# A change to a kernel

A Trainium2 kernel in raw Bass. Each change is traced through the code before it is run; then its result is given, and at the end why.

## The inputs

From the reference program:

~~~python
D_MODEL = 1024
BATCH = 1
SEQ = 1024
DEPTH = 2
GRID_W = 64
CTX_LEN = 256
HEAD_DIM = 64
ROPE_THETA = 10000.0
EPS = 1e-6
ATTN_SCALE = HEAD_DIM ** -0.5
Q_BLOCK = 128
ATT_WIDTH = D_MODEL // 2
ATT_HEADS = ATT_WIDTH // HEAD_DIM
ATT_KV_HEADS = ATT_HEADS // 4
ATT_GROUP = ATT_HEADS // ATT_KV_HEADS
ATT_KV_WIDTH = ATT_KV_HEADS * HEAD_DIM
POOL_WINDOWS = (2, 4, 8, 16)
POOL_WIDTH = D_MODEL // 4
POOL_GROUP_DIM = POOL_WIDTH // len(POOL_WINDOWS)
NA_WIDTH = D_MODEL // 4
NA_HEADS = NA_WIDTH // HEAD_DIM
NA_KH_MAX = 8
NA_KW = 16
MIX_WIDTH = ATT_WIDTH + POOL_WIDTH + NA_WIDTH
IN_SPLITS = (ATT_WIDTH, ATT_KV_WIDTH, ATT_KV_WIDTH, ATT_WIDTH,
             POOL_WIDTH, POOL_WIDTH,
             NA_WIDTH, NA_WIDTH, NA_WIDTH, NA_WIDTH)
IN_OFFSETS = tuple(int(o) for o in np.cumsum((0,) + IN_SPLITS))
IN_WIDTH = IN_OFFSETS[-1]
SPLIT_POINTS = IN_OFFSETS[1:-1]
DEPTH_2 = 1
CHUNK = 64
PLE_DIM = 256
FOX_HEADS = 8
FOX_HEAD_DIM = 64
RWKV_HEADS = 8
DECAY_LORA = 64
def setup_inputs(seed=0):
    out = dict(first_inputs(seed))
    for name, value in second_inputs(seed + 1).items():
        if name != "x":
            out[name + "_2"] = value
    return out
def setup_inputs(seed=0):
    import zlib
    import numpy as np
    out = dict(_drawn_inputs(seed))
    spreads = {}
    factors = {'att_q_gain': 8.0,
     'att_k_gain': 8.0,
     'pool_scale': 3.705,
     'na_q_gain': 8.0,
     'na_k_gain': 8.0,
     'na_rpb': 8.0,
     'k_k_2': 3.84,
     'gn_g_2': 4.255,
     'gn_b_2': 22.029,
     'g_ple_2': 200.0,
     'g_ffn_2': 3.304,
     'conv_b_2': 3.218,
     'p_2': 8.0,
     'w_ple_gate_2': 8.0,
     'w_ple_up_2': 8.0}
    for name, (base, spread) in spreads.items():
        noise = np.random.default_rng([zlib.crc32(name.encode()), seed]).standard_normal(out[name].shape)
        drawn = base * np.exp(spread * noise) if base else spread * noise
        out[name] = __import__('jax').numpy.asarray(drawn.astype(out[name].dtype))
    for name, factor in factors.items():
        out[name] = (out[name] * factor).astype(out[name].dtype)
    return out
~~~

## The kernel

This version passes the check below. Parts that the changes do not touch are left out, as marked.

~~~python
from contextlib import ExitStack
import concourse.bass as bass
import numpy as np
from concourse import mybir
ACT = mybir.ActivationFunctionType
ALU = mybir.AluOpType
AX_X = mybir.AxisListType.X
F32 = mybir.dt.float32
F32R = mybir.dt.float32r
P = 128
D = 1024
KD = D // P
SEQ = 1024
CTX = 256
TOK = SEQ + CTX
HD = 64
GRID_W = 64
ROWS = SEQ // GRID_W
DEPTH = 2
BANK = 512
NEG = -1e30
# ... lines 22 to 28 stand in the diff
RPB_ROW = 2 * GRID_W - 1
CHUNK = 64
D_FF = 2816
FF_TILES = D_FF // P
FF_PART = 8
FOX_TILES = 4
C_LOW = 32
R_TILES = 4
R_ALL = 3 * R_TILES + 2
R_HEADS = 2 * R_TILES
N_CHUNKS = SEQ // CHUNK
LEVELS = 6
GN_EPS = 64e-5
DECAY_RATE = float(np.exp(-0.5))
def constants():
    ident = np.eye(P, dtype=np.float32)
# ... lines 45 to 56 left out
    inv = np.zeros((P, 2, TOK), np.float32)
# ... lines 58 to 69 left out
    i, tt = np.arange(P)[:, None], np.arange(P)[None]
    same = (i // CHUNK) == (tt // CHUNK)
    strict = (same & (i < tt)).astype(np.float32)
    incl = (same & (i <= tt)).astype(np.float32)
    levels = []
# ... lines 75 to 79 left out
    heads = FOX_TILES * 2
    minus_row = np.zeros((P, heads * P), np.float32)
    for part in (0, C_LOW):
        minus_row[part:part + heads] = np.kron(-np.eye(heads), np.ones((1, P)))
    pick = np.zeros((P, NORM_TILES, 2 * NORM_TILES), np.float32)
    spread = np.zeros((2 * NORM_TILES, NORM_TILES, P), np.float32)
    for tile in range(NORM_TILES):
        for h in range(2):
            pick[h * HD:(h + 1) * HD, tile, 2 * tile + h] = 1.0 / HD
            spread[2 * tile + h, tile, h * HD:(h + 1) * HD] = 1.0
    running = np.ones((P, SEQ), np.float32)
    running[:, ::CHUNK] = 0.0
    return {
        "c_minus_row": minus_row, "c_running": running, "c_pick": pick, "c_spread": spread,
# ... lines 94 to 100 stand in the diff
        self.eng, self.sem, self.n = eng, sem, 0
    def done(self, ins):
        self.n = self.n + 1
        ins.then_inc(self.sem, 1)
        self.eng.wait_ge(self.sem, self.n)
class Program:
    def __init__(self, nc, ins, out, stack):
        self.nc, self.ins, self.out, self.stack = nc, ins, out, stack
        self.acc = stack.enter_context(nc.psum_tensor("acc", [P, 2, 3 * BANK], F32))
        self.aux = stack.enter_context(nc.psum_tensor("aux", [P, 2, BANK], F32))
        self.names = 0
        self.semaphores = []
    def sbuf(self, st, name, shape, dtype=F32, side="left"):
        self.names += 1
        return st.enter_context(self.nc.sbuf_tensor(f"{name}_{self.names}", shape, dtype, side=side))
    def pair(self, st, name, shape, side="left"):
        return (self.sbuf(st, name + "_hi", shape, F32R, side), self.sbuf(st, name + "_lo", shape, F32R, side))
    def sem(self, name):
        self.names += 1
        self.semaphores.append(self.nc.alloc_semaphore(f"{name}_{self.names}"))
        return self.semaphores[-1]
# ... lines 122 to 125 left out
def weight_tiles(w, col0=0):
    return lambda t: w[bass.ds(t + col0 // P, 1)].rearrange("t p k n -> p (t k) n")
def load(pg, pairs):
    loaded = pg.sem("operands_loaded")
    with pg.nc.Block() as block:
        @block.sync
        def _(sp):
            for dst, src in pairs:
                sp.dma_start(dst, src).then_inc(loaded, 16)
# ... lines 135 to 137 left out
class Weights:
    def __init__(self, pg, st, nk):
# ... lines 140 to 142 left out
        self.loaded = [pg.sem("weights_loaded") for _ in range(2)]
        self.rounded, self.parted = pg.sem("weights_rounded"), pg.sem("weights_parted")
        self.first_rounded = pg.sem("first_weights_rounded")
def stream_weights(sp, tile_of, w, n):
    with sp.Fori(0, n // 2) as i:
        for b in range(2):
            sp.wait_ge(w.parted, 2 * i + b + 1)
            sp.dma_start(w.raw[:, b], tile_of(2 * i + b)).then_inc(w.loaded[b], 16)
def part_first(nc, dve, w):
    dve.sem_inc(w.parted, 2)
# ... lines 153 to 168 left out
def multiply(nc, pe, w, rhs, acc, chunks, nk, acc_ready, acc_free, n, turns=1):
    hi, lo = rhs
    pe.sem_inc(acc_ready, 2)
# ... lines 172 to 184 left out
def flat(ap):
    return ap.rearrange("p a n -> p (a n)")
def gemm_store(pg, w_of, n, rhs, z, chunks, nk=KD, func=None):
    nc = pg.nc
    width = chunks[-1][0] + chunks[-1][1]
    with ExitStack() as st:
        w = Weights(pg, st, nk)
        acc_ready, acc_free = pg.sem("acc_ready"), pg.sem("acc_free")
        with nc.Block() as block:
# ... lines 194 to 206 left out
            def _(act):
                act.sem_inc(acc_free, 2)
# ... lines 209 to 213 left out
def gemm_gate(pg, w_of, n, rhs, y, y0, chunks, func=ACT.Silu):
# ... lines 215 to 219 left out
        acc_ready, acc_free = pg.sem("acc_ready"), pg.sem("acc_free")
# ... lines 221 to 248 left out
def gemm_residual(pg, w_of, n, rhs, x, parts, nk, store=None):
# ... lines 250 to 253 left out
        acc_ready, acc_free, stored = pg.sem("acc_ready"), pg.sem("acc_free"), pg.sem("stored")
# ... lines 255 to 285 left out
def feature_norm(pg, cn, x, h, width, parts):
    nc = pg.nc
    chunks = [c for c in BOTH if c[0] < width]
    with ExitStack() as st:
# ... lines 290 to 298 left out
        with nc.Block() as block:
            @block.scalar
            def _(act):
# ... lines 302 to 308 left out
                for k in range(KD):
                    act.wait_ge(scaled, len(parts) * (k + 1))
                    for c0, cw, a, shift in parts:
                        cols = slice(c0, c0 + cw)
                        nc.scalar.activation(hi[:, k, cols], u[:, k % 2, cols], ACT.Identity,
                                             bias=0.0 if shift is None else shift(k)).then_inc(rounded, 1)
# ... lines 315 to 348 left out
def part_tiles(pg, tiles, dst, loads=()):
# ... lines 350 to 352 left out
    loaded = pg.sem("operands_loaded")
# ... lines 354 to 372 left out
    nc, I = pg.nc, pg.ins
    chunks = [c for c in BOTH if c[0] < width]
    n = len(jobs)
    heads = 2 * n
# ... lines 377 to 383 left out
        loaded, sq_ready, sq_used = pg.sem("operands_loaded"), pg.sem("squares_ready"), pg.sem("squares_used")
        rms_ready, inverted, spread_ready, normed = pg.sem("rms_ready"), pg.sem("inverted"), pg.sem("spread_ready"), pg.sem("normed")
        rot_ready, rot_used, level_ready, done = pg.sem("rot_ready"), pg.sem("rot_used"), pg.sem("level_ready"), pg.sem("done")
# ... lines 387 to 466 left out
    turned, copied = pg.sem("turned"), pg.sem("copied")
# ... lines 468 to 474 left out
                    mm = nc.tensor.transpose(pg.aux[:, g % 2, j * P:(j + 1) * P], tile, cn["ident"][:])
# ... lines 476 to 483 left out
    turned, rounded, parted = pg.sem("turned"), pg.sem("rounded"), pg.sem("parted")
# ... lines 485 to 494 left out
                    mm = nc.tensor.transpose(pg.aux[:, j % 2, i * P:(i + 1) * P], tile, cn["ident"][:])
# ... lines 496 to 510 left out
        self.v_hi, self.v_lo, self.bias = v_hi, v_lo, bias
        self.out_rows, self.sum_rows = (slice(HD, P), slice(0, HD)) if ones_first else (slice(0, HD), slice(HD, P))
def softmax_attention(pg, cn, heads, q_cols, mask=None):
# ... lines 514 to 518 left out
        for q0, qn, tiles in head.blocks:
# ... lines 520 to 527 left out
        count, more, done = first_exp[h + 1] - first_exp[h], len(heads[h + 1].maxima) if h + 1 < n else 0, 0
# ... lines 529 to 544 left out
    with ExitStack() as st:
# ... lines 546 to 551 left out
        cleared, q_rounded, q_parted = pg.sem("cleared"), pg.sem("q_rounded"), pg.sem("q_parted")
        k_rounded, k_parted = pg.sem("k_rounded"), pg.sem("k_parted")
        max_scored, max_done = pg.sem("max_scored"), pg.sem("max_done")
        row_made, row_copied = pg.sem("row_made"), pg.sem("row_copied")
        scored, exp_done, p_parted = pg.sem("scored"), pg.sem("exp_done"), pg.sem("p_parted")
        added, out_copied, inverted = pg.sem("added"), pg.sem("out_copied"), [pg.sem("inverted") for _ in range(2)]
        divided, own = pg.sem("divided"), pg.sem("dve_step")
# ... lines 559 to 567 left out
        with nc.Block() as block:
# ... lines 569 to 636 left out
            def _(act):
                def copy_out(blk):
                    first, last, h, q0, qn = blocks[blk]
# ... lines 640 to 646 left out
                for kind, j, *i in order:
# ... lines 648 to 650 left out
                    elif kind == "exp":
                        h, blk, t, q0, qn, skip, masked = exps[j]
                        bias = heads[h].bias(t) if heads[h].bias else 0.0
# ... lines 654 to 663 left out
            def _(dve):
# ... lines 665 to 690 left out
                def invert(blk, piece):
                    first, last, h, q0, qn = blocks[blk]
# ... lines 693 to 713 left out
            def _(pool):
# ... lines 715 to 722 left out
                def divide(blk):
                    first, last, h, q0, qn = blocks[blk]
# ... lines 725 to 735 left out
def part_keys(pg, k, twice, rest):
    nc = pg.nc
    n = k.shape[0] // HD
    rounded, parted, cleared = pg.sem("rounded"), pg.sem("parted"), pg.sem("cleared")
# ... lines 740 to 758 left out
    done = pg.sem("middles_set")
# ... lines 760 to 771 left out
def attention(pg, cn, units, groups, cols, tiles, span):
# ... lines 773 to 775 left out
    for g, (u0, count, dst) in enumerate(groups):
# ... lines 777 to 780 left out
    with ExitStack() as st:
# ... lines 782 to 789 left out
        turned, turn_copied = pg.sem("turned"), pg.sem("turn_copied")
        out_ready, out_copied, own = pg.sem("out_ready"), pg.sem("out_copied"), pg.sem("dve_step")
        with nc.Block() as block:
            @block.tensor
            def _(pe):
# ... lines 795 to 804 left out
                def turn_group(v, i):
# ... lines 806 to 813 left out
                    mm.then_inc(turned, 1)
                def values(g):
                    u0, count, dst = groups[g]
# ... lines 817 to 838 left out
            def _(dve):
                step = Counter(dve, own)
                def copy_turn(v, i):
# ... lines 842 to 844 left out
                    dve.wait_ge(turned, first_turn[v] + i + 1)
# ... lines 846 to 871 left out
            def _(act):
                for u in range(n + 2):
                    v = u - 2
                    if u < n:
                        width = units[u][1]
                        act.wait_ge(max_ready, u + 1)
                        if v >= 0:
                            act.wait_ge(turned, first_turn[v + 1])
                        nc.scalar.activation(probs[:, u % 2, 0:width], pg.acc[:, u % 2, 0:width], ACT.Exp,
                                             bias=neg_max[:, u % 2:u % 2 + 1],
                                             accum_out=sums[:, u % 2:u % 2 + 1]).then_inc(exp_done, 1)
                    if v >= 0 and slot_of[v] == groups[group_of[v]][1] - 1:
                        g = group_of[v]
                        act.wait_ge(out_ready, g + 1)
                        nc.scalar.copy(groups[g][2], value[0:HD, 0:groups[g][1] * P]).then_inc(out_copied, 1)
            @block.gpsimd
            def _(pool):
                for u in range(n):
                    width = units[u][1]
                    pool.wait_ge(inv_ready, u + 1)
                    nc.gpsimd.tensor_scalar(probs[:, u % 2, 0:width], probs[:, u % 2, 0:width],
                                            inv_sums[:, u % 2:u % 2 + 1], None, ALU.mult).then_inc(probs_ready, 1)
# ... lines 894 to 918 stand in the diff
                    sp.wait_ge(beside, 16 * len(loads))
            @block.scalar
            def _(act):
                act.dma_start(cond[:, 0], I["c"]).then_inc(small, 16)
# ... lines 923 to 954 stand in the diff
def pooling(pg, l, z, out, parts):
    nc, I = pg.nc, pg.ins
    width = TOK if len(parts) == 2 else SEQ
    chunks = BOTH if len(parts) == 2 else MAIN
    with ExitStack() as st:
        inv = pg.sbuf(st, "inv_count", [P, 2, TOK])
# ... lines 961 to 963 left out
        loaded, own, cleared = pg.sem("operands_loaded"), pg.sem("dve_step"), pg.sem("weights_cleared")
        pooled, mixed = pg.sem("pooled"), pg.sem("mixed")
        with nc.Block() as block:
            @block.sync
            def _(sp):
                sp.dma_start(inv[:], I["c_inv"]).then_inc(loaded, 16)
                sp.dma_start(scale[:], I["pool_scale"][l]).then_inc(loaded, 16)
                sp.wait_ge(cleared, 1)
# ... lines 972 to 975 left out
            def _(pool):
                nc.gpsimd.memset(wts[:], 0.0).then_inc(cleared, 1)
            @block.vector
            def _(dve):
# ... lines 980 to 983 left out
                for s0, n in parts:
# ... lines 985 to 987 left out
                    for tile in range(2):
                        src, dst = pad
                        step.done(nc.vector.tensor_copy(src[:, tile, POOL_PAD:POOL_PAD + n], z[:, tile, s0:s0 + n]))
                        for level in range(2 * tile + 2):
# ... lines 992 to 1000 left out
                            src, dst = dst, src
# ... lines 1002 to 1005 left out
                dve.sem_inc(pooled, 1)
# ... lines 1007 to 1019 left out
def na_bias(pg, l, table, inner):
    nc, I = pg.nc, pg.ins
    rpb = I["na_rpb"]
    n = NA_SLOTS * GRID_W
    with ExitStack() as st:
# ... lines 1025 to 1028 left out
        cleared, loaded, own = pg.sem("cleared"), pg.sem("masks_loaded"), pg.sem("dve_step")
        placed = [pg.sem("diagonals_loaded") for _ in range(2)]
        flipped, masked = pg.sem("flipped"), pg.sem("masked")
        with nc.Block() as block:
            @block.sync
            def _(sp):
                sp.dma_start(mask[:], I["c_colmask"]).then_inc(loaded, 16)
                sp.dma_start(flip[:], I["c_flip"]).then_inc(loaded, 16)
                sp.wait_ge(cleared, 1)
                for h in range(NA_HEADS):
                    if h >= 2:
                        sp.wait_ge(flipped, h - 1)
                    for a in range(2):
                        first = (l * NA_HEADS + h) * 15 * RPB_ROW
                        src = bass.AP(rpb.tensor, first, [[1, GRID_W], [RPB_ROW, 15], [1, GRID_W]])
                        sp.dma_start(diag[a * 64:a * 64 + 64, h % 2, a:a + 15, :], src).then_inc(placed[h % 2], 16)
            @block.tensor
            def _(pe):
                pe.wait_ge(loaded, 32)
                for h in range(NA_HEADS):
                    pe.wait_ge(placed[h % 2], 32 * (h // 2 + 1))
# ... lines 1050 to 1056 left out
            def _(dve):
                step = Counter(dve, own)
                nc.vector.memset(diag[:], 0.0).then_inc(cleared, 1)
                dve.wait_ge(loaded, 32)
                step.done(nc.vector.tensor_scalar(fill[:], mask[:], -1.0, -NEG, ALU.add, ALU.mult))
                for h in range(NA_HEADS):
                    dve.wait_ge(flipped, h + 1)
                    across = lambda m: m[:].unsqueeze(1).to_broadcast([P, NA_SLOTS, GRID_W])
                    nc.vector.tensor_tensor(table[:, h], pg.acc[:, h % 2, 0:n].rearrange("p (a n) -> p a n", n=GRID_W),
                                            across(mask), ALU.mult).then_inc(masked, 1)
# ... lines 1067 to 1072 left out
def first_block(pg, cn, x_dram):
    nc, I = pg.nc, pg.ins
    with ExitStack() as both:
# ... lines 1076 to 1078 left out
        def norm_in(l, xT, loads):
            mod = mods[l]
# ... lines 1081 to 1087 left out
        for l in range(DEPTH):
            last = l == DEPTH - 1
            with ExitStack() as end:
# ... lines 1091 to 1094 left out
                mod = mods[l]
# ... lines 1096 to 1102 left out
def mixers(pg, cn, l, feats, st):
    nc, I = pg.nc, pg.ins
# ... lines 1105 to 1140 left out
        softmax_attention(pg, cn, [query_head(h) for h in range(8)], SEQ + q_ctx * P)
# ... lines 1142 to 1151 left out
    with ExitStack() as na:
# ... lines 1153 to 1167 left out
        units, groups = [], []
# ... lines 1169 to 1200 left out
        acc_ready, acc_free = pg.sem("acc_ready"), pg.sem("acc_free")
# ... lines 1202 to 1241 left out
        acc_ready, acc_free = pg.sem("acc_ready"), pg.sem("acc_free")
        raw_used, diff_ready, cleared = pg.sem("raw_used"), pg.sem("diff_ready"), pg.sem("cleared")
# ... lines 1244 to 1281 left out
        acc_ready, acc_free = pg.sem("acc_ready"), pg.sem("acc_free")
# ... lines 1283 to 1316 left out
        acc_ready, acc_free = pg.sem("acc_ready"), pg.sem("acc_free")
# ... lines 1318 to 1365 left out
def forget_sums(pg, cn, h, c_parts, minus_c):
    nc, I = pg.nc, pg.ins
    n = FOX_TILES * 2
    with ExitStack() as st:
# ... lines 1370 to 1372 left out
        bias = pg.sbuf(st, "b_f", [n, 1])
        logit, mag, soft, ones, c_sum = (pg.sbuf(st, k, [n, SEQ]) for k in ("logit", "magnitude", "softplus", "ones", "c_sum"))
        summed, c_rounded, turned = pg.sem("summed"), pg.sem("c_rounded"), pg.sem("turned")
        loaded, made, act_step, own = pg.sem("operands_loaded"), pg.sem("logits_made"), pg.sem("act_step"), pg.sem("dve_step")
# ... lines 1377 to 1392 left out
                    mm = nc.tensor.transpose(pg.aux[:, 0, t * n:(t + 1) * n], c_sum[:, t * P:(t + 1) * P], cn["ident"][0:n, 0:n])
# ... lines 1394 to 1423 left out
def forgetting_attention(pg, cn, h, yT):
    nc, I = pg.nc, pg.ins
    n_heads, n_tiles = FOX_TILES * 2, SEQ // P
    with ExitStack() as st:
# ... lines 1428 to 1443 left out
        with ExitStack() as prep:
            gains = pg.sbuf(prep, "gains", [P, 2])
            rows, masks = pg.sbuf(prep, "minus_row", [P, n_heads * P]), pg.sbuf(prep, "causal", [P, 2, P])
# ... lines 1447 to 1453 left out
        def forgetting_head(i):
# ... lines 1455 to 1466 left out
            return Head(q[lo:lo + HD, i // 2, :], maxima, blocks, yT[:, i // 2, :], k[:, i // 2, :], lambda t: beside_middle(v_hi, t, i),
                        lambda t: beside_middle(v_lo, t, i), k=k[lo:lo + HD, i // 2, :],
                        bias=lambda t: minus_c[:, t, i:i + 1], ones_first=i % 2 == 1)
        softmax_attention(pg, cn, [forgetting_head(i) for i in range(n_heads)], SEQ, mask=causal[:, 1, :])
def round_operands(pg, pairs):
    done = pg.sem("rounded")
# ... lines 1473 to 1478 left out
def rwkv_prepare(pg, cn, z, cols, a_in, b_in, bonus, end_decay):
    nc, I = pg.nc, pg.ins
    with ExitStack() as st:
        lora = pg.sbuf(st, "lora", [P, R_TILES * P])
        running = pg.sbuf(st, "running", [P, SEQ])
        sig, total, before, inv, cur, prev, rate, kk, sq = (
            pg.sbuf(st, k, [P, SEQ]) for k in ("sig", "total", "before", "inv_decay", "decay", "prev_decay", "rate", "kk", "sq"))
        loaded, turned = pg.sem("operands_loaded"), pg.sem("tanh_done")
# ... lines 1487 to 1489 left out
        own = pg.sem("dve_step")
        with nc.Block() as block:
# ... lines 1492 to 1497 left out
            def _(act):
                low = z[0:HD, 3 * R_TILES, :]
                nc.scalar.activation(low, low, ACT.Tanh).then_inc(turned, 1)
                gate = z[:, 3 * R_TILES + 1, :]
                nc.scalar.activation(gate, gate, ACT.Sigmoid).then_inc(turned, 1)
                for p in range(R_TILES):
# ... lines 1504 to 1506 left out
                    nc.scalar.activation(sig[:], pg.acc[:, 0, 0:SEQ], ACT.Sigmoid, bias=cols["w0_2"][:, p:p + 1]).then_inc(sig_ready, 1)
                    nc.scalar.activation(rate[:], pg.acc[:, 1, 0:SEQ], ACT.Sigmoid, bias=cols["a0_2"][:, p:p + 1]).then_inc(rate_ready, 1)
# ... lines 1509 to 1512 left out
                    nc.scalar.activation(inv[:], total[:], ACT.Exp, scale=DECAY_RATE).then_inc(decay_ready, 1)
                    nc.scalar.activation(prev[:], before[:], ACT.Exp, scale=-DECAY_RATE).then_inc(decay_ready, 1)
                    act.wait_ge(ksum_ready, p + 1)
                    nc.scalar.activation(sq[:], flat(pg.aux[:]), ACT.Sqrt, scale=float(HD)).then_inc(krms_ready, 1)
            @block.tensor
            def _(pe):
                pe.wait_ge(loaded, 48)
                pe.wait_ge(turned, 2)
                for p in range(R_TILES):
                    for part, lo, used in ((0, 0, sig_ready), (1, HD, rate_ready)):
                        if p >= 1:
                            pe.wait_ge(used, p)
# ... lines 1525 to 1540 left out
            def _(dve):
                step = Counter(dve, own)
                tt, stt = nc.vector.tensor_tensor, nc.vector.scalar_tensor_tensor
                dve.wait_ge(loaded, 48)
                for p in range(R_TILES):
# ... lines 1546 to 1549 left out
                    nc.vector.tensor_tensor_scan(total[:], running[:], sig[:], 0.0, ALU.mult, ALU.add).then_inc(total_ready, 1)
                    dve.wait_ge(total_ready, 2 * p + 1)
                    tt(before[:], total[:], sig[:], ALU.subtract).then_inc(total_ready, 1)
# ... lines 1553 to 1570 left out
                    stt(bonus[:, p, :], flat(pg.aux[:]), float(HD), v, ALU.mult, ALU.mult).then_inc(tile_done, 1)
                dve.wait_ge(tile_done, R_TILES)
def rwkv_scan(pg, cn, z, a_in, b_in, end_decay):
    nc, I = pg.nc, pg.ins
    H, n_tiles = R_HEADS, SEQ // P
    AB, AK, RB, RK, TURN_BK, TURN_V, FIRST = range(7)
    inner_steps = [AB, AK, RB, RK, TURN_BK, TURN_V, FIRST]
    for j in range(1, LEVELS):
        inner_steps += [("g", j)] + ([("t", j)] if j < LEVELS - 1 else []) + [("tt", j)]
    Q = len(inner_steps)
    at = {s: i for i, s in enumerate(inner_steps)}
# ... lines 1582 to 1584 left out
    for t in range(n_tiles):
        if t + 1 < n_tiles:
            done = 0
            for i, s in enumerate(inner_steps):
                order.append((t + 1, s, None))
                while done < len(outer_steps) and (done + 1) * Q <= (i + 1) * len(outer_steps):
                    order.append((t, None, outer_steps[done]))
                    done += 1
        else:
            order += [(t, None, s) for s in outer_steps]
    with ExitStack() as st:
        masks = {k: pg.sbuf(st, k, [P, P]) for k in ("strict", "incl")}
# ... lines 1597 to 1617 stand in the diff
        def slot(h):
            return h % 2 * (H // 2) + h // 2
        r_of = lambda h, t: head(z[:, 0:R_TILES, :], h, t)
        k_of = lambda h, t: head(z[:, R_TILES:2 * R_TILES, :], h, t)
        a_of = lambda h, t: head(a_in, h, t)
        b_of = lambda h, t: head(b_in, h, t)
        with nc.Block() as block:
            @block.sync
            def _(sp):
# ... lines 1627 to 1639 stand in the diff
                            mm = nc.tensor.matmul(heads[:, slot(h)], lhs(h, t), rhs(h, t), start=True, stop=True)
                    elif s == TURN_BK:
                        for i, src in enumerate((b_in, z[:, R_TILES:2 * R_TILES, :])):
                            for p in range(R_TILES):
                                c0 = i * BANK + p * P
                                mm = nc.tensor.transpose(dst[:, c0:c0 + P], src[:, p, t * P:(t + 1) * P], cn["ident"][:])
                    elif s == TURN_V:
                        for p in range(R_TILES):
                            mm = nc.tensor.transpose(dst[:, p * P:(p + 1) * P], z[:, 2 * R_TILES + p, t * P:(t + 1) * P], cn["ident"][:])
# ... lines 1649 to 1655 stand in the diff
                            pe.wait_ge(level_ready, t * LEVELS + j + 1)
                            pe.wait_ge(used, t * Q + (at[FIRST] if j == 1 else at["t", j - 1]) + 1)
                        else:
# ... lines 1659 to 1671 stand in the diff
                    rows, cols = slice(ci * CHUNK, (ci + 1) * CHUNK), slice(ci * CHUNK, (ci + 1) * CHUNK)
                    pair = lambda ap, p: ap[:, p, n * CHUNK:(n + 1) * CHUNK]
                    mine = lambda h: slice(h * CHUNK, (h + 1) * CHUNK)
                    value = lambda h: tok[rows, b, 2, h * HD:(h + 1) * HD]
                    if s == 0:
                        pe.wait_ge(state_ready, n + 1)
                        pe.wait_ge(used, t * Q + at[TURN_V] + 1)
# ... lines 1679 to 1687 left out
                    elif s == 1:
# ... lines 1689 to 1693 left out
                        for h in range(H):
                            nc.tensor.matmul(ps_y[:, mine(h)], value(h), rk_t[rows, b, slot(h), cols],
                                             start=False, stop=False, skip_group_check=True)
                        for p in range(R_TILES):
                            nc.tensor.matmul(ps_s[:, p * P:(p + 1) * P], tok[rows, b, 1, p * P:(p + 1) * P],
                                             tok[rows, b, 2, p * P:(p + 1) * P], start=(p == 0), stop=False, skip_group_check=True)
                    elif s == 2:
                        pe.wait_ge(x_copied, n + 1)
                        pe.wait_ge(used, (t + 1) * Q)
# ... lines 1703 to 1709 stand in the diff
                        for p in range(R_TILES):
                            mm = nc.tensor.matmul(ps_s[:, p * P:(p + 1) * P], tok[rows, b, 0, p * P:(p + 1) * P],
                                                  u_sb[rows, p * P:(p + 1) * P], start=False, stop=True, skip_group_check=True)
                        mm.then_inc(sum_ready, 1)
                        for h in range(H):
                            mm = nc.tensor.matmul(ps_y[:, mine(h)], u_sb[rows, mine(h)], rb_t[rows, b, slot(h), cols],
                                                  start=False, stop=True, skip_group_check=True)
                        mm.then_inc(y_ready, 1)
                for t, s_in, s_out in order:
                    if s_in is not None:
                        inner(t, s_in)
                    else:
                        outer(t, *s_out)
            @block.vector
            def _(dve):
                step = Counter(dve, own)
# ... lines 1726 to 1735 stand in the diff
                    elif s in (AK, RB, RK):
                        if t >= 2 and s == AK:
                            dve.wait_ge(y_ready, 2 * (t - 1))
                        dst, m = {AK: (ak_t, "strict"), RB: (rb_t, "incl"), RK: (rk_t, "incl")}[s]
                        op = tt(dst[:, b], heads, across(masks[m][:]), ALU.mult)
                    elif s == TURN_BK:
                        op = nc.vector.tensor_copy(tok[:, b, 0:2, :], src.rearrange("p (a n) -> p a n", a=2))
# ... lines 1743 to 1755 stand in the diff
                    if s == 3:
                        dve.wait_ge(sum_ready, n + 1)
                        if n >= 1:
                            dve.wait_ge(state_ready, n + 1)
                        sums = ps_s.rearrange("p (a n) -> p a n", a=R_TILES)
                        step.done(tt(state[0:HD, :, 0:HD], state[0:HD, :, 0:HD], sums[0:HD, :, 0:HD], ALU.add))
                        step.done(tt(state[HD:P, :, HD:P], state[HD:P, :, HD:P], sums[HD:P, :, HD:P], ALU.add))
                        tt(state[:], state[:], end_decay[:, :, n:n + 1].to_broadcast([P, R_TILES, P]), ALU.mult).then_inc(state_ready, 1)
                for t, s_in, s_out in order:
                    if s_in is not None:
                        inner(t, s_in)
                    else:
# ... lines 1768 to 1775 stand in the diff
                    if s == 0:
                        act.wait_ge(x_ready, n + 1)
                        nc.scalar.copy(x_sb[rows, :], ps_x).then_inc(x_copied, 1)
                    elif s == 2:
                        act.wait_ge(u_ready, n + 1)
                        nc.scalar.copy(u_sb[rows, :], ps_u).then_inc(u_copied, 1)
                    elif s == 3:
                        act.wait_ge(y_ready, n + 1)
                        tokens = slice(n * CHUNK, (n + 1) * CHUNK)
                        heads = ps_y.rearrange("p (a b n) -> p a b n", b=2, n=CHUNK)
                        for odd in range(2):
# ... lines 1787 to 1793 stand in the diff
                    if n >= 2:
                        pool.wait_ge(made, (n - 2) // LEVELS * Q + at["g", (n - 2) % LEVELS] + 1)
                    nc.gpsimd.tensor_tensor(level_t[:, n % 2], ab_t[:], across(levels[:, j, :]), ALU.mult).then_inc(level_ready, 1)
                for t in range(n_tiles):
# ... lines 1798 to 1806 stand in the diff
def rwkv_finish(pg, cn, z, cols, y, bonus):
    nc, I = pg.nc, pg.ins
    with ExitStack() as st:
        w = pg.sbuf(st, "w_gate_up", [P, R_TILES * P])
        sq, rstd = pg.sbuf(st, "sq", [P, SEQ]), pg.sbuf(st, "rstd", [P, SEQ])
        eps = pg.sbuf(st, "gn_eps", [P, 1])
        loaded, eps_made = pg.sem("operands_loaded"), pg.sem("eps_made")
        gate_ready, mean_ready, centred, sq_ready = pg.sem("gate_ready"), pg.sem("mean_ready"), pg.sem("centred"), pg.sem("sq_ready")
        var_ready, std_ready, done, own = pg.sem("var_ready"), pg.sem("std_ready"), pg.sem("tile_done"), pg.sem("dve_step")
        with nc.Block() as block:
# ... lines 1817 to 1839 left out
            def _(act):
                act.wait_ge(eps_made, 1)
                for p in range(R_TILES):
# ... lines 1843 to 1847 left out
                    nc.scalar.activation(rstd[:], pg.acc[:, 1, 0:SEQ], ACT.Sqrt, bias=eps[:]).then_inc(std_ready, 1)
            @block.vector
            def _(dve):
                step = Counter(dve, own)
                tt, stt = nc.vector.tensor_tensor, nc.vector.scalar_tensor_tensor
                nc.vector.memset(eps[:], GN_EPS).then_inc(eps_made, 1)
                for p in range(R_TILES):
                    col = lambda name: cols[name][:, p:p + 1]
                    dve.wait_ge(mean_ready, p + 1)
                    tt(y[:, p, :], y[:, p, :], pg.acc[:, 0, 0:SEQ], ALU.subtract).then_inc(centred, 1)
# ... lines 1858 to 1862 left out
                    tt(bonus[:, p, :], bonus[:, p, :], flat(pg.aux[:]), ALU.mult).then_inc(done, 1)
                dve.wait_ge(done, R_TILES)
def feed_forward_up(pg, h, conv, conv_b, t0, n, g):
    nc, I = pg.nc, pg.ins
    w_up = I["w_up_2"]
    hi, lo = g
    with ExitStack() as st:
# ... lines 1870 to 1872 left out
        acc_ready, raw_ready, raw_used = pg.sem("acc_ready"), pg.sem("raw_ready"), pg.sem("raw_used")
        cleared, conv_done, gelu_done = pg.sem("cleared"), pg.sem("conv_done"), pg.sem("gelu_done")
        gated, rounded, g_parted = pg.sem("gated"), pg.sem("rounded"), pg.sem("g_parted")
        with nc.Block() as block:
            @block.sync
            def _(sp):
                with sp.Fori(0, n) as i:
                    for b in range(2):
                        sp.wait_ge(w.parted, 2 * i + b + 1)
                        sp.dma_start(w.raw[:, b], weight_tiles(w_up, (t0 + b * FF_TILES) * P)(i)).then_inc(w.loaded[b], 16)
# ... lines 1883 to 1889 left out
            def _(act):
                act.sem_inc(raw_ready, 2)
                with act.Fori(0, n) as i:
                    for b in range(2):
                        act.wait_ge(acc_ready, 2 * i + b + 3)
                        act.wait_ge(raw_used, 2 * i + b + 1)
                        nc.scalar.copy(raw[:, b, 2:], pg.acc[:, b, 0:SEQ]).then_inc(raw_ready, 1)
# ... lines 1897 to 1900 left out
                    nc.scalar.copy(flat(hi[:, bass.ds(i, 1), :]), u[:, 0]).then_inc(rounded, 1)
            @block.vector
            def _(dve):
                part_first(nc, dve, w)
                stt = nc.vector.scalar_tensor_tensor
                for b in range(2):
                    nc.vector.memset(raw[:, b, 0:2], 0.0).then_inc(cleared, 1)
                dve.wait_ge(cleared, 2)
                dve.sem_inc(raw_used, 2)
                dve.sem_inc(g_parted, 1)
                with dve.Fori(0, n) as i:
                    for b in range(2):
# ... lines 1913 to 1916 left out
                        nc.vector.tensor_scalar(u[:, b], raw[:, b, 0:SEQ], col(conv[0]), col(conv_b), ALU.mult, ALU.add).then_inc(conv_done, 1)
# ... lines 1918 to 1931 left out
    nc, I = pg.nc, pg.ins
# ... lines 1933 to 1935 left out
        cols = {k: pg.sbuf(st, k, list(I[k].shape)) for k in names}
# ... lines 1937 to 1994 left out
def build(nc, ins, out):
    with ExitStack() as stack:
        pg = Program(nc, ins, out, stack)
        cn = {k: pg.sbuf(stack, k, [P, P]) for k in ("ident", "head_mean", "rot", "mean")}
        cn["eps"] = pg.sbuf(stack, "eps", [P, 1])
        pg.ones = pg.sbuf(stack, "ones", [P, 1])
        cn["ident_r"] = pg.sbuf(stack, "ident_rounded", [P, P], F32R)
        made = pg.sem("constants_made")
        loaded = pg.sem("constants_loaded")
# ... lines 2004 to 2074 left out
~~~

## The check

Each version is built for the chip and then run in the instruction-level simulator with its race detector on. The run must end, and the outputs must be finite and agree with the reference within bounds. A version can fail by a data race, a semaphore race, a deadlock, NaN or inf, wrong values, a read of memory that it has not written, or a refusal by the build. The simulator fills memory that was never written with NaN and refuses most reads of bytes that still belong to an earlier tile.

## Change 1, to the kernel above

~~~diff
--- before.py
+++ after.py
@@ -22,7 +22,6 @@
 EPS = 1e-6
 ATTN_SCALE = HD ** -0.5
 POOL_PAD = 8
-MOD_SLOTS = 6
 NORM_TILES = 8
 NA_HEADS = 4
 NA_SLOTS = 16
@@ -94,7 +93,7 @@
         "c_ident": ident, "c_head_mean": head_mean, "c_rot": rot, "c_flip": np.kron(np.eye(2), np.eye(GRID_W)[::-1]).astype(np.float32),
         "c_cos": np.cos(ang).astype(np.float32), "c_sin": np.sin(ang).astype(np.float32),
         "c_inv": inv, "c_colmask": col, "c_causal": np.stack([causal, causal.T], 1),
-        "c_strict": strict, "c_incl": incl, "c_levels": np.stack(levels, 1),
+        "c_strict": strict, "c_incl": incl, "c_same": np.concatenate([np.eye(CHUNK, dtype=np.float32)] * 2, 0), "c_levels": np.stack(levels, 1),
     }
 class Counter:
     def __init__(self, eng, sem):
@@ -894,25 +893,28 @@
 def modulation(pg, cn, l, mod, gain_x, gain_c, loads):
     nc, I = pg.nc, pg.ins
     n = 3 * KD
+    wide = BANK // P
+    groups = n // wide
     with ExitStack() as st:
-        slots = pg.sbuf(st, "weights", [P, MOD_SLOTS, KD, P])
+        slots = pg.sbuf(st, "weights", [P, 2, wide, KD, P])
         cond = pg.sbuf(st, "cond", [P, 2, KD])
         act_c = pg.sbuf(st, "act_c", [P, KD, 2])
+        rows = pg.sbuf(st, "rows", [2, n * P])
         bias = pg.sbuf(st, "bias", [P, n])
         gain = pg.sbuf(st, "gain", [P, KD])
-        loaded = [pg.sem("weights_loaded") for _ in range(MOD_SLOTS)]
-        small, acc_ready, acc_free = pg.sem("small_loaded"), pg.sem("acc_ready"), pg.sem("acc_free")
-        cond_ready, own, beside = pg.sem("cond_ready"), pg.sem("dve_step"), pg.sem("operands_loaded")
+        loaded = [pg.sem("weights_loaded") for _ in range(2)]
+        small, acc_ready, copied = pg.sem("small_loaded"), pg.sem("acc_ready"), pg.sem("row_copied")
+        cond_ready, turned, beside, own = pg.sem("cond_ready"), pg.sem("turned"), pg.sem("operands_loaded"), pg.sem("dve_step")
         with nc.Block() as block:
-            def stream(queue, first):
-                tile_of = weight_tiles(I["w_mod"][l])
-                with queue.Fori(0, n // MOD_SLOTS) as i:
-                    for b in range(first, MOD_SLOTS, 2):
-                        queue.wait_ge(acc_ready, MOD_SLOTS * i + b + 1)
-                        queue.dma_start(slots[:, b], tile_of(MOD_SLOTS * i + b)).then_inc(loaded[b], 16)
+            def fetch(queue, g):
+                if g >= 2:
+                    queue.wait_ge(acc_ready, g - 1)
+                tiles = I["w_mod"][l, g * wide:(g + 1) * wide].rearrange("t p k n -> p t k n")
+                queue.dma_start(slots[:, g % 2], tiles).then_inc(loaded[g % 2], 16)
             @block.sync
             def _(sp):
-                stream(sp, 0)
+                for g in range(0, groups, 2):
+                    fetch(sp, g)
                 for dst, src in loads:
                     sp.dma_start(dst, src).then_inc(beside, 16)
                 if loads:
@@ -923,32 +925,36 @@
                 act.dma_start(cond[:, 1], I["c_ctx"]).then_inc(small, 16)
                 act.dma_start(bias[:], I["b_mod"][l]).then_inc(small, 16)
                 act.dma_start(gain[:], I["norm_gain"][l]).then_inc(small, 16)
+                fetch(act, 1)
                 act.wait_ge(small, 64)
                 nc.scalar.activation(act_c[:].rearrange("p k s -> p s k"), cond[:], ACT.Silu).then_inc(cond_ready, 1)
-                stream(act, 1)
+                for g in range(groups):
+                    act.wait_ge(acc_ready, g + 1)
+                    nc.scalar.copy(rows[:, g * BANK:(g + 1) * BANK], pg.acc[0:2, g % 2, 0:BANK]).then_inc(copied, 1)
+                    if g % 2 == 1 and g + 2 < groups:
+                        fetch(act, g + 2)
             @block.tensor
             def _(pe):
                 pe.wait_ge(cond_ready, 1)
-                pe.sem_inc(acc_ready, MOD_SLOTS)
-                with pe.Fori(0, n // MOD_SLOTS) as i:
-                    for b in range(MOD_SLOTS):
-                        pe.wait_ge(loaded[b], 16 * i + 16)
-                        pe.wait_ge(acc_free, MOD_SLOTS * i + b + 1)
-                        for k in range(KD):
-                            mm = nc.tensor.matmul(pg.acc[:, b % 2, 0:2], slots[:, b, k, :], act_c[:, k, :],
-                                                  start=(k == 0), stop=(k == KD - 1))
-                        mm.then_inc(acc_ready, 1)
+                for g in range(groups):
+                    pe.wait_ge(loaded[g % 2], 16 * (g // 2 + 1))
+                    if g >= 2:
+                        pe.wait_ge(copied, g - 1)
+                    for k in range(KD):
+                        mm = nc.tensor.matmul(pg.acc[0:2, g % 2, 0:BANK], act_c[:, k, :], slots[:, g % 2, :, k, :],
+                                              start=(k == 0), stop=(k == KD - 1))
+                    mm.then_inc(acc_ready, 1)
+                pe.wait_ge(copied, groups)
+                for m in range(n):
+                    mm = nc.tensor.transpose(pg.aux[:, 0, 2 * m:2 * m + 2], rows[:, m * P:(m + 1) * P], cn["ident"][0:2, 0:2])
+                mm.then_inc(turned, 1)
             @block.vector
             def _(dve):
                 step = Counter(dve, own)
                 dve.wait_ge(small, 64)
-                dve.sem_inc(acc_free, 2)
-                with dve.Fori(0, n // 2) as i:
-                    for b in range(2):
-                        dve.wait_ge(acc_ready, 2 * i + b + MOD_SLOTS + 1)
-                        nc.vector.tensor_scalar(flat(mod[:, bass.ds(2 * i + b, 1), :]), pg.acc[:, b, 0:2],
-                                                bias[:, bass.ds(2 * i + b, 1)], None, ALU.add).then_inc(acc_free, 1)
-                dve.wait_ge(acc_free, n + 2)
+                dve.wait_ge(turned, 1)
+                step.done(nc.vector.tensor_tensor(mod[:], pg.aux[:, 0, 0:2 * n].rearrange("p (m s) -> p m s", s=2),
+                                                  bias[:].unsqueeze(2).to_broadcast([P, n, 2]), ALU.add))
                 for s, g in ((0, gain_x), (1, gain_c)):
                     step.done(nc.vector.tensor_scalar(g[:], mod[:, KD:2 * KD, s], 1.0, None, ALU.add))
                     step.done(nc.vector.tensor_tensor(g[:], g[:], gain[:], ALU.mult))
@@ -1597,21 +1603,26 @@
         levels = pg.sbuf(st, "levels", [P, LEVELS, P])
         ab_t = pg.sbuf(st, "ab_t", [P, H, P])
         level_t = pg.sbuf(st, "level_t", [P, 2, H, P])
-        inv = pg.sbuf(st, "inverse", [P, H, P])
-        inv_t = pg.sbuf(st, "inverse_t", [P, 2, H, P])
-        g_sb = pg.sbuf(st, "g", [P, H, P])
+        same = pg.sbuf(st, "same", [P, CHUNK])
+        inv = pg.sbuf(st, "inverse", [P, H, CHUNK])
+        inv_t = pg.sbuf(st, "inverse_t", [P, 2, H, CHUNK])
+        g_sb = pg.sbuf(st, "g", [P, H, CHUNK])
+        inv_t_diag, g_diag = pg.sbuf(st, "inverse_t_diagonal", [P, H, P]), pg.sbuf(st, "g_diagonal", [P, H, P])
         ak_t, rb_t, rk_t = (pg.sbuf(st, k, [P, 2, H, P]) for k in ("ak_t", "rb_t", "rk_t"))
         tok = pg.sbuf(st, "token_major", [P, 2, 3, R_TILES * P])
         x_sb, u_sb = pg.sbuf(st, "x", [P, H * CHUNK]), pg.sbuf(st, "u", [P, H * CHUNK])
         state = pg.sbuf(st, "state", [P, R_TILES, P])
         region = [pg.acc[:, b, 0:SEQ] for b in range(2)]
         by_head = [r.rearrange("p (h n) -> p h n", h=H) for r in region]
+        below = [r[:, 0:H * CHUNK].rearrange("p (h n) -> p h n", h=H) for r in region]
+        chunk_rows = [slice(c * CHUNK, (c + 1) * CHUNK) for c in range(2)]
         ps_x, ps_u = pg.aux[0:CHUNK, 0, :], pg.aux[0:CHUNK, 1, :]
         ps_s, ps_y = pg.acc[:, 0, SEQ:SEQ + BANK], pg.acc[0:CHUNK, 1, SEQ:SEQ + BANK]
         loaded, made, used = pg.sem("masks_loaded"), pg.sem("inner_made"), pg.sem("inner_used")
         level_ready, start_ready, pool_step = pg.sem("level_ready"), pg.sem("inverse_started"), pg.sem("pool_step")
         x_ready, x_copied, u_ready, u_copied = pg.sem("x_ready"), pg.sem("x_copied"), pg.sem("u_ready"), pg.sem("u_copied")
         sum_ready, state_ready, y_ready, y_copied = pg.sem("sum_ready"), pg.sem("state_ready"), pg.sem("y_ready"), pg.sem("y_copied")
+        g_placed, start_placed, inv_placed, cleared = pg.sem("g_placed"), pg.sem("start_placed"), pg.sem("inverse_placed"), pg.sem("cleared")
         own = pg.sem("dve_step")
         def head(ap, h, t):
             return ap[h % 2 * HD:(h % 2 + 1) * HD, h // 2, t * P:(t + 1) * P]
@@ -1627,13 +1638,17 @@
                 sp.dma_start(masks["strict"][:], I["c_strict"]).then_inc(loaded, 16)
                 sp.dma_start(masks["incl"][:], I["c_incl"]).then_inc(loaded, 16)
                 sp.dma_start(levels[:], I["c_levels"]).then_inc(loaded, 16)
+                sp.dma_start(same[:], I["c_same"]).then_inc(loaded, 16)
             @block.tensor
             def _(pe):
                 def inner(t, s):
                     q = t * Q + at[s]
-                    dst, heads = region[q % 2], by_head[q % 2]
+                    dst, heads, out = region[q % 2], by_head[q % 2], below[q % 2]
                     if q >= 2:
                         pe.wait_ge(used, q - 1)
+                        before = inner_steps[(q - 2) % Q]
+                        if isinstance(before, tuple) and before[0] == "g":
+                            pe.wait_ge(g_placed, 2 * ((q - 2) // Q * (LEVELS - 1) + before[1]))
                     if s in (AB, AK, RB, RK):
                         lhs, rhs = {AB: (b_of, a_of), AK: (k_of, a_of), RB: (b_of, r_of), RK: (k_of, r_of)}[s]
                         for h in range(H):
@@ -1649,7 +1664,7 @@
                     elif s == FIRST:
                         pe.wait_ge(level_ready, t * LEVELS + 1)
                         for h in range(H):
-                            mm = nc.tensor.matmul(heads[:, h], level_t[:, t * LEVELS % 2, h, :], cn["ident"][:], start=True, stop=True)
+                            mm = nc.tensor.matmul(out[:, h], level_t[:, t * LEVELS % 2, h, :], same[:], start=True, stop=True)
                     else:
                         kind, j = s
                         if kind == "g":
@@ -1659,13 +1674,18 @@
                             pe.wait_ge(used, t * Q + at["g", j] + 1)
                             if j == 1:
                                 pe.wait_ge(start_ready, t + 1)
+                                pe.wait_ge(start_placed, 2 * (t + 1))
                             else:
                                 pe.wait_ge(used, t * Q + at["tt", j - 1] + 1)
+                            if kind == "tt":
+                                pe.wait_ge(g_placed, 2 * (t * (LEVELS - 1) + j))
+                            elif j >= 2:
+                                pe.wait_ge(inv_placed, 2 * (t * (LEVELS - 3) + j - 1))
                         for h in range(H):
                             lhs, rhs = {"g": (level_t[:, (t * LEVELS + j) % 2, h, :], inv[:, h, :]),
-                                        "t": (inv_t[:, t % 2, h, :], g_sb[:, h, :]),
-                                        "tt": (g_sb[:, h, :], inv_t[:, t % 2, h, :])}[kind]
-                            mm = nc.tensor.matmul(heads[:, h], lhs, rhs, start=True, stop=True)
+                                        "t": (inv_t_diag[:, h, :], g_sb[:, h, :]),
+                                        "tt": (g_diag[:, h, :], inv_t[:, t % 2, h, :])}[kind]
+                            mm = nc.tensor.matmul(out[:, h], lhs, rhs, start=True, stop=True)
                     mm.then_inc(made, 1)
                 def outer(t, ci, s):
                     n, b = 2 * t + ci, t % 2
@@ -1703,7 +1723,7 @@
                         if n >= 1:
                             pe.wait_ge(u_copied, n)
                         for h in range(H):
-                            mm = nc.tensor.matmul(ps_u[:, mine(h)], inv_t[rows, b, slot(h), cols], x_sb[rows, mine(h)], start=True, stop=True)
+                            mm = nc.tensor.matmul(ps_u[:, mine(h)], inv_t[rows, b, slot(h), :], x_sb[rows, mine(h)], start=True, stop=True)
                         mm.then_inc(u_ready, 1)
                     else:
                         pe.wait_ge(u_copied, n + 1)
@@ -1726,10 +1746,11 @@
                 tt = nc.vector.tensor_tensor
                 across = lambda m: m.unsqueeze(1).to_broadcast([P, H, P])
                 nc.vector.memset(state[:], 0.0).then_inc(state_ready, 1)
-                dve.wait_ge(loaded, 48)
+                nc.vector.memset(g_diag[:], 0.0).then_inc(cleared, 1)
+                dve.wait_ge(loaded, 64)
                 def inner(t, s):
                     q, b = t * Q + at[s], t % 2
-                    src, heads = region[q % 2], by_head[q % 2]
+                    src, heads, out = region[q % 2], by_head[q % 2], below[q % 2]
                     dve.wait_ge(made, q + 1)
                     if s == AB:
                         op = tt(ab_t[:], heads, across(masks["strict"][:]), ALU.mult)
@@ -1743,13 +1764,13 @@
                     elif s == TURN_V:
                         op = nc.vector.tensor_copy(tok[:, b, 2, :], src[:, 0:BANK])
                     elif s == FIRST:
-                        op = tt(inv[:], heads, across(cn["ident"][:]), ALU.add)
+                        op = tt(inv[:], out, same[:].unsqueeze(1).to_broadcast([P, H, CHUNK]), ALU.add)
                     elif s[0] == "g":
-                        op = nc.vector.tensor_copy(g_sb[:], heads)
+                        op = nc.vector.tensor_copy(g_sb[:], out)
                     elif s[0] == "t":
-                        op = tt(inv[:], inv[:], heads, ALU.add)
+                        op = tt(inv[:], inv[:], out, ALU.add)
                     else:
-                        op = tt(inv_t[:, b], inv_t[:, b], heads, ALU.add)
+                        op = tt(inv_t[:, b], inv_t[:, b], out, ALU.add)
                     op.then_inc(used, 1)
                 def outer(t, ci, s):
                     n = 2 * t + ci
@@ -1768,8 +1789,24 @@
                         outer(t, *s_out)
             @block.scalar
             def _(act):
+                def place(dst, src, placed):
+                    for c, rows in enumerate(chunk_rows):
+                        nc.scalar.copy(dst[rows, :, rows], src[rows]).then_inc(placed, 1)
+                act.wait_ge(cleared, 1)
                 for t, s_in, s_out in order:
                     if s_out is None:
+                        if s_in == FIRST:
+                            act.wait_ge(start_ready, t + 1)
+                            if t >= 2:
+                                act.wait_ge(y_ready, 2 * (t - 1))
+                            for rows in chunk_rows:
+                                nc.scalar.copy(inv_t[rows, t % 2], inv_t_diag[rows, :, rows]).then_inc(start_placed, 1)
+                        elif isinstance(s_in, tuple) and s_in[0] == "g":
+                            act.wait_ge(made, t * Q + at[s_in] + 1)
+                            place(g_diag, below[(t * Q + at[s_in]) % 2], g_placed)
+                        elif isinstance(s_in, tuple) and s_in[0] == "tt" and s_in[1] < LEVELS - 2:
+                            act.wait_ge(used, t * Q + at[s_in] + 1)
+                            place(inv_t_diag, inv_t[:, t % 2], inv_placed)
                         continue
                     ci, s = s_out
                     n, rows = 2 * t + ci, slice(ci * CHUNK, (ci + 1) * CHUNK)
@@ -1787,7 +1824,7 @@
                             nc.scalar.copy(a_in[odd * HD:(odd + 1) * HD, :, tokens], heads[:, :, odd, :]).then_inc(y_copied, 1)
             @block.gpsimd
             def _(pool):
-                pool.wait_ge(loaded, 48)
+                pool.wait_ge(loaded, 64)
                 across = lambda m: m.unsqueeze(1).to_broadcast([P, H, P])
                 def level(t, j):
                     n = t * LEVELS + j
@@ -1798,9 +1835,10 @@
                     pool.wait_ge(used, t * Q + at[AB] + 1)
                     level(t, 0)
                     pool.wait_ge(level_ready, t * LEVELS + 1)
-                    if t >= 2:
-                        pool.wait_ge(y_ready, 2 * (t - 1))
-                    nc.gpsimd.tensor_tensor(inv_t[:, t % 2], level_t[:, t * LEVELS % 2], across(cn["ident"][:]), ALU.add).then_inc(start_ready, 1)
+                    if t >= 1:
+                        pool.wait_ge(made, (t - 1) * Q + at["t", LEVELS - 2] + 1)
+                    first = level_t[:, t * LEVELS % 2]
+                    nc.gpsimd.tensor_tensor(inv_t_diag[:], first, across(cn["ident"][:]), ALU.add).then_inc(start_ready, 1)
                     pool.wait_ge(start_ready, t + 1)
                     for j in range(1, LEVELS):
                         level(t, j)
~~~

### Trace

1. Hunks in order.
 - `MOD_SLOTS` is removed.
 - Constant `c_same` is added: two stacked 64x64 identities, [128, 64].
 - `modulation`: `slots` becomes [P, 2, 4, 8, 128], `rows` [2, 3072] is new, weights become the moving operand into `pg.acc[0:2, g % 2, 0:512]`, rows are transposed into `pg.aux` bank 0, and semaphores `copied` and `turned` appear.
 - `rwkv_scan` allocations: `inv`, `inv_t` and `g_sb` shrink to 64 columns; `same`, `inv_t_diag`, `g_diag`, `below` and four semaphores are new.
 - PE, DVE, ACT and Pool bodies: block-compact products, with ACT building the diagonal copies.

2. Removed name and shapes in `modulation`. Every printed use of `MOD_SLOTS` goes with it. n = 24, wide = 4, groups = 6. `I["w_mod"][l, g*4:(g+1)*4]` rearranged to p t k n is [128, 4, 8, 128], equal to `slots[:, g % 2]`.

3. Weight buffers. SP fetches g = 0, 2, 4; ACT fetches 1, then 3 after copy 1, then 5 after copy 3. Fetch 2 waits `acc_ready` 1, which group 0's last matmul raises. PE took group 0 only after `loaded[0]` reached 16, so fetch 2's increments cannot blend with fetch 0's. Fetch 5 waits `acc_ready` 4, after group 3. PE's waits run 16, 16, 32, 32, 48, 48. Each semaphore has one DMA in flight, as the Trainium skill asks.

4. Does ACT holding fetch 3 behind its copies make a cycle? ACT waits `acc_ready` 2 for copy 1; PE reaches that with groups 0 and 1, both fetched at the start. PE group 3 waits `loaded[1]` 32 and `copied` 2, which ACT has raised by then. No cycle.

5. Matmul legality. Stationary `act_c[:, k, :]` is [128, 2]; moving `slots[:, g % 2, :, k, :]` is 4 x 128 = 512 elements; the output is 2 partitions by 512 fp32, one bank. The halves of `acc` are 3 banks each, so g % 2 picks bank 0 or 3. PE reuses a bank for g >= 2 after `copied` g-1, the copy of g-2.

6. Transposes. `pe.wait_ge(copied, groups)` covers all 3072 columns of `rows`. Input [2, 128] with a 2x2 identity gives [128, 2] at columns 2m, ending at 48. DVE waits `turned` on the last one, and matmuls finish in order. `mod[:, KD:2*KD, s]` shows `mod` as [P, 24, 2], matching the PSUM view and the broadcast bias. `small` 64 covers `bias` and `gain`. The load of `cn["ident"]` is in omitted lines.

7. Space. `modulation` grows 8192 + 12288 = 20480 bytes per partition; what is live around it is not printed, so no total can be formed. `rwkv_scan` loses 2048 + 4096 + 2048 and gains 256 + 4096 + 4096: a net +256 bytes.

8. Algebra in the scan. `level_t` is block diagonal, so `level_t.T @ same` folds it into 64 columns without mixing, and `inv = out + same` is the compact I + L. g: block-diagonal `level_t.T` times compact `inv` stays compact. t: `inv_t_diag.T @ g_sb`. tt: `g_diag.T @ inv_t`. Each stationary is a full block diagonal, each moving compact. Outer step 2 takes `inv_t[rows, b, slot(h), :]`, the same 64x64 block.

9. First writes. `g_diag` is memset by DVE; ACT waits `cleared` 1 before writing its diagonal blocks. Pool writes all of `inv_t_diag` as level plus identity, so its off-diagonal blocks are zero. `inv_t` is written by ACT at FIRST over both halves. `same` has the fourth load; DVE and Pool wait 64, and PE reaches FIRST through `level_ready`.

10. Counts. LEVELS = 6, so Q = 7 + 14 = 21. g runs j = 1..5, so `g_placed` after (t, j) is 2(5t + j); tt waits exactly that. `inv_placed` rises after tt 1..3, 2(3t + j) in all; step t at j waits 2(3t + j - 1): tile 0 j = 2 waits 2, j = 4 waits 6; tile 1 j = 2 waits 8. These agree.

11. Reuse of a PSUM region after ACT reads it. For q-2 being g, PE waits `g_placed` as well as `used`. At AB of the next tile, (q-2) % 21 = 19 is g5, and (q-2)//Q is the old tile, so it waits 2(5t + 5). Covered across the tile edge.

12. Overwriting `g_diag`: ACT's placement for g j waits `made` of g j, and PE's tt j-1 is earlier in its in-order matmul stream. Overwriting `inv_t_diag`: placement after tt j waits `used` of tt j, behind t j. Pool at tile t >= 1 waits `made` through t4 of tile t-1, its last reader; ACT's last placement was awaited by that t4, and ACT's FIRST read by t1 through `start_placed`.

13. Could DVE update `inv_t` at tt j+1 while ACT still copies it after tt j? DVE waits `made` of tt j+1, behind PE's t j+1, which waited `inv_placed` for j. For j = 1, 2, 3 that t step exists; after tt4 no copy is made. DVE's tt1 is behind PE's wait on `start_placed`. ACT's FIRST write at t >= 2 waits `y_ready` 2(t-1), past outer n = 2t-3, the last reader of tile t-2.

14. Deadlock over ACT's new entries: ACT walks the same `order` as PE and DVE. Its g entry needs `made` at the same position, its tt entry `used` at the same position, its FIRST entry Pool's start, which needs AB and tile t-1's t4. PE's new waits name strictly earlier positions. Each wait points backward or to the same entry on PE or DVE, so no ring forms in the printed lines.

15. One new pairing remains: for each g, DVE's `tensor_copy(g_sb[:], out)` and ACT's `place(g_diag, below[...])` both wait only `made` of that q and read the same bank. Values cannot change, and PE waits for both before writing again. However, the Trainium skill states that on silicon ScalarE and VectorE reads of one bank and quadrant at once raise a collision. Whether the detector counts two reads as a conflict is not shown; for ordinary data races two reads do not clash.

16. Weighing: counts, shapes, first writes and reuse all close. The riskiest new access is ACT's read of `below` beside DVE's; against later writes it is closed by `pe.wait_ge(g_placed, ...)`. As a read-read pair it remains the main doubt, with unsummed space in `modulation` a lesser one. The forecast is a pass; should it fail, a PSUM bank conflict is likeliest.

Verdict before the run: it passes the check (chance of passing: 76 in 100).

### Result

The version failed with a data race.

~~~text
PsumBankConflict: PSUM bank conflict (core 0): Activation READ(acc) and the earlier DVE READ(acc) both use PSUM bank 3, partitions 0-31, and nothing orders them: the earlier instruction is DVE instruction #1380 and engine Activation is only synchronized with DVE instructions through #1379.
Prior Instruction I-22474 : DVE TensorCopy wait:S[inner_made_694]>=8 out=[dt.float32@g_683_set:[[512, 128], [1, 512]]] in=[dt.float32@acc_set+1536:[[3072, 128], [1, 512]]]  update:S[inner_used_695]++1
Current Instruction I-22919 : ACT TensorCopy wait:S[inner_made_694]>=8 out=[dt.float32@g_diagonal_685_set:[[1024, 64], [128, 8], [1, 64]]] in=[dt.float32@acc_set+1536:[[3072, 64], [1, 512]]]  update:S[g_placed_707]++1
~~~

## Trying a fix

Step 15 found this: I-22474 is DVE's `tensor_copy(g_sb[:], out)`, I-22919 ACT's `place(g_diag, ...)`; both wait `inner_made_694` >= 8 and read bank 3. ACT must instead wait for DVE's `used` increment at the same position; PE already holds the bank until `g_placed`.

~~~diff
--- before.py
+++ after.py
@@ -1803,5 +1803,5 @@
                                 nc.scalar.copy(inv_t[rows, t % 2], inv_t_diag[rows, :, rows]).then_inc(start_placed, 1)
                         elif isinstance(s_in, tuple) and s_in[0] == "g":
-                            act.wait_ge(made, t * Q + at[s_in] + 1)
+                            act.wait_ge(used, t * Q + at[s_in] + 1)
                             place(g_diag, below[(t * Q + at[s_in]) % 2], g_placed)
                         elif isinstance(s_in, tuple) and s_in[0] == "tt" and s_in[1] < LEVELS - 2:
~~~

DVE's increment of `used` completes its read of the bank and follows its own wait on `made`, so ACT's copies come after both the matmuls and DVE. PE's `g_placed` wait still guards the next write. The new ACT wait names the same position in `order`, and DVE reaches it without later ACT work, so no ring is expected. What remains is a fault hidden later in the scan or in left-out lines, or a numerical slip. Chance of passing: 88 in 100.

The patched version passed the check.

The run confirms that ACT's wait on `used` orders its read of the bank behind DVE's; the patched version was not run on a chip. The patch cures the fault and keeps every part of the change. It gives up the overlap of ACT's placement with DVE's `tensor_copy`. The opposite order, with DVE waiting for `g_placed` before its copy, would be another place to mend; no run tested it.

## Why change 1 failed

The check wants an order between two engines' reads of one bank and partition quadrant, as the message shows. The Trainium skill's PSUM page agrees: a ScalarE read against a VectorE read raises `PSUM_COLLISION`, and colliding readers mostly get wrong data. Before the change DVE alone read the bank at a `g` step. Since one increment releases both, overlap on a chip is likely and would be harmful; not run.

The trace in hindsight. Step 15 went wrong. It found the exact pair and cited the skill's collision rule, then set the rule aside with "Values cannot change" and "for ordinary data races two reads do not clash".

The first phrase is false on silicon, where the skill's PSUM page reports colliding reads returning wrong data. The second applies a memory-race rule to a bank rule that counts reads against reads. That the detector would let reads through was assumed without support.

Step 16 then ranked a certain unordered pair as a doubt. Step 11 holds, but it closes PE's later write and not this pair; the patched version still relies on it. The counts in steps 7, 10 and 13 hold on recount. Space in `modulation` was a doubt, not a fault.

To carry over. When a change gives a second engine its own access to a PSUM bank, read or write, check that a wait orders it against every access of another engine to the same bank and quadrant, disjoint columns included. Two waits on the same matmul increment do not order them, and reading on both sides is no excuse under the PSUM collision rule.
